# A change to a kernel

A Trainium2 kernel in raw Bass. Each change is traced through the code before it is run; then its result is given, and at the end why.

## The inputs

From the reference program:

~~~python
D_MODEL = 1024
BATCH = 1
SEQ = 2048
DEPTH = 1
DEC_BATCH = 1
DEC_SEQ = 64
PAST_LEN = 512
CHUNK = 64
EPS = 1e-6
GLA_HEADS = 4
GLA_DK = 64
GLA_DV = 128
GLA_KW = GLA_HEADS * GLA_DK
GLA_VW = GLA_HEADS * GLA_DV
GLA_RANK = 16
GLA_TAU = 16.0
POOL_WINDOWS = (2, 4, 8, 16)
POOL_GROUPS = 4
POOL_GW = 128
POOL_W = POOL_GROUPS * POOL_GW
POOL_BUF = 15
GDN_HEADS = 4
GDN_DK = 128
GDN_DV = 128
GDN_KW = GDN_HEADS * GDN_DK
GDN_VW = GDN_HEADS * GDN_DV
CONV_W = 4
GDN_CONV_CH = 2 * GDN_KW + GDN_VW
N_BRANCH = 3
SPLIT_SIZES = (GLA_KW, GLA_KW, GLA_VW, GLA_RANK, GLA_VW,
               POOL_W, POOL_W,
               GDN_CONV_CH, GDN_HEADS, GDN_HEADS, GDN_VW,
               N_BRANCH * D_MODEL)
D_IN = sum(SPLIT_SIZES)
kernel_name = 'hybrid_gla_pool_gdn_stream_step'
_drawn_inputs = setup_inputs
def setup_inputs(seed: int = 0) -> dict:
    key = jax.random.key(seed)
    ks = jax.random.split(key, 24)
    f32 = jnp.float32
    def nrm(k, shape, scale):
        return jax.random.normal(k, shape, f32) * scale
    dt = jnp.exp(jax.random.uniform(ks[21], (DEPTH, GDN_HEADS), f32, math.log(1e-3), math.log(1e-1)))
    return {
        'x_prompt': nrm(ks[0], (BATCH, SEQ, D_MODEL), 1.0),
        'x_sample': nrm(ks[1], (DEC_BATCH, DEC_SEQ, D_MODEL), 1.0),
        'state_gla': nrm(ks[2], (DEPTH, DEC_BATCH, GLA_HEADS, GLA_DK, GLA_DV), 0.3),
        'state_gdn': nrm(ks[3], (DEPTH, DEC_BATCH, GDN_HEADS, GDN_DK, GDN_DV), 0.1),
        'cache_gdn_conv': nrm(ks[4], (DEPTH, DEC_BATCH, CONV_W - 1, GDN_CONV_CH), 1.0),
        'cache_pool': nrm(ks[5], (DEPTH, DEC_BATCH, POOL_BUF, POOL_W), 1.0),
        'norm_pre': 1.0 + nrm(ks[6], (DEPTH, D_MODEL), 0.05),
        'w_in': nrm(ks[7], (DEPTH, D_MODEL, D_IN), D_MODEL ** -0.5),
        'gla_wf2': nrm(ks[8], (DEPTH, GLA_RANK, GLA_KW), GLA_RANK ** -0.5),
        'gla_bf': nrm(ks[9], (DEPTH, GLA_KW), 0.1),
        'gla_norm': 1.0 + nrm(ks[10], (DEPTH, GLA_VW), 0.05),
        'gla_wo': nrm(ks[11], (DEPTH, GLA_VW, D_MODEL), GLA_VW ** -0.5),
        'pool_w': nrm(ks[12], (DEPTH, POOL_GROUPS, POOL_GW, POOL_GW), POOL_GW ** -0.5),
        'pool_scale': 1.0 + nrm(ks[13], (DEPTH, POOL_W), 0.1),
        'pool_wo': nrm(ks[14], (DEPTH, POOL_W, D_MODEL), POOL_W ** -0.5),
        'gdn_conv': nrm(ks[15], (DEPTH, CONV_W, GDN_CONV_CH), CONV_W ** -0.5),
        'gdn_a_log': jnp.log(jax.random.uniform(ks[16], (DEPTH, GDN_HEADS), f32, 1.0, 16.0)),
        'gdn_dt_bias': dt + jnp.log(-jnp.expm1(-dt)),
        'gdn_norm': 1.0 + nrm(ks[17], (DEPTH, GDN_VW), 0.05),
        'gdn_wo': nrm(ks[18], (DEPTH, GDN_VW, D_MODEL), GDN_VW ** -0.5),
        'w_out': nrm(ks[19], (DEPTH, D_MODEL, D_MODEL), D_MODEL ** -0.5),
        'norm_post': 1.0 + nrm(ks[20], (DEPTH, D_MODEL), 0.05),
    }
def setup_inputs(seed=0):
    import zlib
    import numpy as np
    out = dict(_drawn_inputs(seed))
    spreads = {}
    factors = {}
    for name, (base, spread) in spreads.items():
        noise = np.random.default_rng([zlib.crc32(name.encode()), seed]).standard_normal(out[name].shape)
        drawn = base * np.exp(spread * noise) if base else spread * noise
        out[name] = jnp.asarray(drawn.astype(out[name].dtype))
    for name, factor in factors.items():
        out[name] = (out[name] * factor).astype(out[name].dtype)
    return out
~~~

## The kernel

This version passes the check below. Parts that the changes do not touch are left out, as marked.

~~~python
from contextlib import ExitStack
import concourse.bass as bass
from concourse import mybir
F32 = mybir.dt.float32
F32R = mybir.dt.float32r
ALU = mybir.AluOpType
ACT = mybir.ActivationFunctionType
P = 128
DM = 1024
KD = DM // P
NP_ = 2048
NS_ = 64
NT = NP_ + NS_
TILES = 6
TW = NT // TILES
HEADS = 4
CHUNKS = NP_ // P
EPS = 1e-6
LEVELS = 7
ROW = 2144
POOL_HALO = 15
CONV_HALO = 3
C_IDENT = 0
# ... lines 24 to 26 left out
M_UPPER = 0
# ... lines 28 to 35 stand in the diff
F_POOL = F_SILU + 8
# ... lines 37 to 42 stand in the diff
A_CONV = A_POOL + 4
A_GATE = A_CONV + 12
R_GLA_Q, R_GLA_K, R_GLA_V = 0, 2, 4
R_LOGF = 8
# ... lines 47 to 53 left out
AT_F, AT_G, AT_B = 0, 32, 64
# ... lines 55 to 58 left out
class Held:
    def __init__(self, nc):
        self.nc, self.semaphores = nc, []
    def add(self, semaphore):
        self.semaphores.append(semaphore)
        return semaphore
    def __enter__(self):
        return self
# ... lines 67 to 72 stand in the diff
    tiles = CHUNKS + 1
    with ExitStack() as ctx, Held(nc) as held:
        def sb(name, shape, dt=F32):
            return ctx.enter_context(nc.sbuf_tensor(name, shape, dt))
        def sem(name):
            return held.add(nc.alloc_semaphore(name))
# ... lines 79 to 82 left out
        sums = sb("sums", [P, 2])
# ... lines 84 to 87 left out
        ident = consts[:, C_IDENT:C_IDENT + P]
# ... lines 89 to 98 left out
        with nc.Block() as block:
# ... lines 100 to 113 left out
            def _(act):
# ... lines 115 to 123 left out
                                         scale=-0.5).then_inc(rstd_ready, 1)
# ... lines 125 to 130 stand in the diff
                    statistics(i * 2 + 1, i, 1)
# ... lines 132 to 164 left out
            def _(pe):
# ... lines 166 to 173 left out
                with pe.Fori(1, CHUNKS // 2) as i:
                    for u in range(2):
                        pe.wait_ge(lo_ready, i * 2 + (u - 1))
# ... lines 177 to 183 stand in the diff
        def sem(name):
            return held.add(nc.alloc_semaphore(name))
# ... lines 186 to 188 left out
        X = sb("row_x", [P, 2, ROW])
        Y = sb("row_y", [P, 2, ROW])
        T = sb("row_t", [P, ROW])
# ... lines 192 to 208 left out
        dense_ready = sem("dense_ready")
        act_free = sem("act_free")
# ... lines 211 to 237 left out
        gate_stored = [sem("gate_stored0"), sem("gate_stored1")]
        feat, gates, outs = d["feat"], d["gates"], d["branch_out"]
        PARAMS = 12 * 16
        with nc.Block() as block:
            @block.gpsimd
            def _(pool):
                def split(i, f, p):
                    pool.wait_ge(w_landed[p], i * 16 + 16)
                    raw = w_raw[:, p].rearrange("p (k m) -> p k m", k=KD)
                    nc.gpsimd.tensor_tensor(w_hi[:, p], raw, zeros, ALU.add).then_inc(w_high, 1)
                    pool.wait_ge(w_high, f + 1)
                    nc.gpsimd.tensor_tensor(w_lo[:, p], raw, w_hi[:, p].bitcast(F32),
                                            ALU.subtract).then_inc(w_split, 1)
                nc.gpsimd.memset(zero[:, :], 0.0).then_inc(zero_set, 1)
# ... lines 252 to 263 stand in the diff
                    pe.wait_ge(w_split, f + 1)
# ... lines 265 to 328 left out
                    square_sums(i * 2 + 2)
# ... lines 330 to 336 stand in the diff
            def _(act):
                def tiles(f, write):
# ... lines 339 to 344 stand in the diff
                def special(t, tile):
                    mm = nc.scalar.copy(X[:, 0, t * TW:(t + 1) * TW], tile)
                    mm.then_inc(act_free, 1)
# ... lines 348 to 420 left out
                def norm_exp(j, q_scale):
# ... lines 422 to 425 left out
                    else:
                        nc.scalar.activation(T[:, 0:NT], T[:, 0:NT], ACT.Exp,
                                             scale=-0.5).then_inc(norm_ready, 1)
# ... lines 429 to 434 stand in the diff
                    for t in range(TILES):
                        act.wait_ge(dense_ready, j * TILES + (F_CONV * TILES + t + 1))
# ... lines 437 to 456 left out
# ... lines 457 to 464 stand in the diff
                act.wait_ge(qkv_stored[1], 6 * 16)
# ... lines 466 to 472 stand in the diff
            @block.vector
            def _(dve):
# ... lines 475 to 627 left out
                conv_silu(9, 0, last=True)
                conv(10, 1, 5 * 16)
# ... lines 630 to 635 stand in the diff
                    sp.dma_start(w_raw[:, p], d["w_in"][bass.ds(f, 1)].rearrange("a p n -> p (a n)")) \
# ... lines 637 to 693 left out
                store(feat[:, R_GDN_V + 3], Y[:, 0, 0:NT], qkv_ready, 12, qkv_stored[0])
                sp.dma_start(d["new_pool_prompt"], pool_out[:, 0]).then_inc(caches_stored, 16)
# ... lines 696 to 714 stand in the diff
            return ctx.enter_context(nc.sbuf_tensor(name, shape, dt))
# ... lines 716 to 721 stand in the diff
# ... lines 722 to 728 left out
        M = sb("M", [P, HEADS, P])
        M0 = sb("M0", [P, HEADS, P])
        X = sb("X", [P, HEADS, P])
        XT = sb("XT", [P, HEADS, P])
        XTb = sb("XTb", [P, HEADS, P])
        Z = sb("Z", [P, HEADS, P])
# ... lines 735 to 740 left out
        U = sb("U", [P, HEADS, P])
        state = sb("state", [P, HEADS, P])
        b_sum = sb("b_sum", [P, 2, P])
# ... lines 744 to 750 stand in the diff
        gla_state = sb("gla_state", [P, HEADS, P])
# ... lines 752 to 776 stand in the diff
        z_ready = held.add(nc.alloc_semaphore("z_ready"))
        z_taken = held.add(nc.alloc_semaphore("z_taken"))
        x_products = held.add(nc.alloc_semaphore("x_products"))
# ... lines 780 to 785 stand in the diff
        state_landed = held.add(nc.alloc_semaphore("state_landed"))
        state_stored = held.add(nc.alloc_semaphore("state_stored"))
# ... lines 788 to 794 stand in the diff
# ... lines 795 to 800 left out
        def half_of(h):
            return slice(64 * (h % 2), 64 * (h % 2) + 64)
        def levels_of(n):
            return n.bit_length() - 1
        with nc.Block() as block:
            @block.sync
# ... lines 807 to 812 stand in the diff
                    now(sp, "out_ready", c)
# ... lines 814 to 829 stand in the diff
                sp.dma_start(d["new_gdn_prompt"].rearrange("h d v -> d h v"), state[:, :, :]).then_inc(state_stored, 16)
                for h in range(HEADS):
                    sp.dma_start(d["new_gla_prompt"][h], gla_state[half_of(h), h]).then_inc(state_stored, 16)
# ... lines 833 to 840 left out
                for h in range(HEADS):
                    sp.dma_start(d["new_gla_sample"][h], gla_state[half_of(h), h]).then_inc(state_stored, 16)
# ... lines 843 to 848 stand in the diff
# ... lines 849 to 851 left out
            def _(pe):
                matmul, transpose = nc.tensor.matmul, nc.tensor.transpose
# ... lines 854 to 859 stand in the diff
# ... lines 860 to 862 left out
                    mm.then_inc(S["vt"], 1)
                    before(pe, "dSg_taken", c)
# ... lines 865 to 873 stand in the diff
                                    upper[0:n, 0:n], start=True, stop=True)
                    mm.then_inc(S["grow"], 1)
# ... lines 876 to 881 left out
                    for h in range(HEADS):
# ... lines 883 to 901 stand in the diff
                    mm.then_inc(S["R"], 1)
                    def pairs(h):
                        rows = half_of(h)
                        b = h // 2
                        if h == 0:
                            now(pe, "KF_ready", c)
                            now(pe, "QF_ready", c)
# ... lines 909 to 949 stand in the diff
                    for h in range(HEADS):
                        matmul(ring[1][:, h, 0:n], gla_v[0:n, h], gla_att[0:n, h, 0:n], start=True, stop=False)
# ... lines 952 to 955 left out
                    now(pe, "XTb_ready", c)
# ... lines 957 to 962 stand in the diff
# ... lines 963 to 970 left out
                    mm.then_inc(S["dS"], 1)
# ... lines 972 to 980 stand in the diff
# ... lines 981 to 983 left out
            def _(act):
                copy, activation = nc.scalar.copy, nc.scalar.activation
                def head_norm(c, n, which, ready, taken, done):
                    s = sq[which][:, :, 0:n]
                    now(act, ready, c)
                    activation(s, ring[which][:, :, 0:n], ACT.Ln, bias=eps[:, 0:1], scale=1.0 / P) \
# ... lines 990 to 995 stand in the diff
                    before(act, "R_taken", c)
                    copy(v_tok[0:n], ring[1][0:n]).then_inc(S["vt_taken"], 1)
                    now(act, "grow", c)
                    before(act, "dec_args", c)
                    copy(g_row[:, :, 0:n], ring[0][:, :, 0:n]).then_inc(S["grow_taken"], 1)
                    now(act, "grow_taken", c)
# ... lines 1002 to 1007 stand in the diff
# ... lines 1008 to 1015 left out
# ... lines 1016 to 1021 stand in the diff
                    before(act, "outg_ready", c)
# ... lines 1023 to 1035 stand in the diff
                tt = nc.gpsimd.tensor_tensor
                def chunk(c, i, p, n):
                    I = inputs[:, p]
                    def over_heads(x):
                        return x.rearrange("p (a b) -> p a b", a=1).to_broadcast([n, HEADS, n])
# ... lines 1041 to 1064 left out
                    for b in range(2):
                        last = tt(QF[:, :, b, 0:n], q[:, :, b].to_broadcast([P, LEVELS + 1, n]),
                                  F[:, 0:LEVELS + 1, b, 0:n], ALU.mult)
# ... lines 1068 to 1073 stand in the diff
                    tt(out_sb[0][:, :, 0:n], oz[0][:, :, 0:n], sq[0][:, :, 0:n], ALU.mult).then_inc(S["out_ready"], 1)
# ... lines 1075 to 1080 left out
            def _(dve):
                tt, stt, cp = nc.vector.tensor_tensor, nc.vector.scalar_tensor_tensor, nc.vector.tensor_copy
                def chunk(c, i, p, n):
                    I = inputs[:, p]
                    L = levels_of(n)
                    def over_heads(x, m=HEADS):
                        return x.rearrange("p (a b) -> p a b", a=1).to_broadcast([n, m, n])
# ... lines 1088 to 1140 left out
                    now(dve, "vt_taken", c)
# ... lines 1142 to 1167 stand in the diff
                        now(dve, name + "_squared", c)
# ... lines 1169 to 1208 left out
def branch_phase(nc, d):
    K = 12
    TT = 256
    TILES_B = NP_ // TT
    with ExitStack() as ctx, Held(nc) as held:
        def sb(name, shape, dt=F32):
            return ctx.enter_context(nc.sbuf_tensor(name, shape, dt))
        def sem(name):
            return held.add(nc.alloc_semaphore(name))
# ... lines 1218 to 1223 left out
        gate = sb("gate", [P, 2, 12, TT])
# ... lines 1225 to 1228 left out
        wo_landed = [sem("wo_landed0"), sem("wo_landed1")]
# ... lines 1230 to 1235 stand in the diff
        outs, gates = d["branch_out"], d["gates"]
# ... lines 1237 to 1239 left out
        with nc.Block() as block:
# ... lines 1241 to 1278 left out
            def _(act):
                def tile(t, i, p, n):
                    act.wait_ge(o_landed, t * 16 + 16)
# ... lines 1282 to 1287 stand in the diff
                def tile(t, i, p, n):
# ... lines 1289 to 1305 left out
            def _(dve):
                def low(t, p, n):
                    dve.wait_ge(o_high, t + 1)
                    nc.vector.tensor_tensor(o_lo[:, p, :, 0:n], o_raw[:, :, 0:n],
                                            o_hi[:, p, :, 0:n].bitcast(F32), ALU.subtract).then_inc(o_split, 1)
# ... lines 1311 to 1317 stand in the diff
                    nc.vector.tensor_tensor(prod[:, m % 2, :, 0:n], y[:, m % 2, 0:3, 0:n], g,
                                            ALU.mult).then_inc(y_gated, 1)
# ... lines 1320 to 1352 left out
def output_phase(nc, d):
    with ExitStack() as ctx, Held(nc) as held:
        def sb(name, shape, dt=F32):
            return ctx.enter_context(nc.sbuf_tensor(name, shape, dt))
        def sem(name):
            return held.add(nc.alloc_semaphore(name))
# ... lines 1359 to 1386 left out
        with nc.Block() as block:
# ... lines 1388 to 1418 left out
            def _(act):
# ... lines 1420 to 1424 left out
                def statistics(t, p, n):
# ... lines 1426 to 1433 left out
# ... lines 1434 to 1439 stand in the diff
# ... lines 1440 to 1495 left out
            def _(pool):
                def tile(t, i, p, n):
# ... lines 1498 to 1501 left out
                    nc.gpsimd.tensor_tensor(result[0:n, p], normed[0:n, p], x_in[0:n, p],
                                            ALU.add).then_inc(result_ready, 1)
                per_tile(pool, tile)
# ... lines 1505 to 1516 stand in the diff
    import numpy as np
# ... lines 1518 to 1520 left out
    row, col = i[:, None], i[None, :]
    c[:, C_IDENT:C_IDENT + P] = np.eye(P)
    c[:, C_ONES:C_ONES + P] = 1
    c[:, C_CNT:C_CNT + 16] = 1.0 / (1 + np.arange(16))
# ... lines 1525 to 1536 stand in the diff
    x = {k: np.asarray(v) for k, v in x.items()}
# ... lines 1538 to 1607 left out
~~~

## The check

Each version is built for the chip and then run in the instruction-level simulator with its race detector on. The run must end, and the outputs must be finite and agree with the reference within bounds. A version can fail by a data race, a semaphore race, a deadlock, NaN or inf, wrong values, a read of memory that it has not written, or a refusal by the build. The simulator fills memory that was never written with NaN and refuses most reads of bytes that still belong to an earlier tile.

## Change 1, to the kernel above

~~~diff
--- before.py
+++ after.py
@@ -28,8 +28,9 @@
 M_NEG = M_UPPER + P
 M_POS = M_NEG + P
 M_LOW = M_POS + P
-M_LOWT = M_LOW + LEVELS * P
-M_END = M_LOWT + (LEVELS + 1) * P
+M_PAIRS = M_LOW + P
+HALF = P // 2
+M_END = M_PAIRS + LEVELS * HALF
 F_SPECIAL = 0
 F_COPY = 1
 F_SILU = F_COPY + 8
@@ -37,6 +38,9 @@
 F_CONV = F_POOL + 8
 F_GATE = F_CONV + 12
 F_END = F_GATE + 24
+LATE_GATES = CHUNKS
+EARLY_GATES = 24 - LATE_GATES
+F_LATE = F_GATE + EARLY_GATES
 A_SPECIAL = 0
 A_COPY = 1
 A_POOL = A_COPY + 8
@@ -67,6 +71,14 @@
     def __exit__(self, *error):
         self.nc.clear_and_free_semaphores(self.semaphores)
         self.nc.all_engine_barrier()
+def use_log_exp_tables(nc):
+    nc.scalar.preload_act_table_set("natural_log_exp_and_others")
+def second_halves(x, s):
+    return x.rearrange("p h (m t) -> p h m t", t=2 * s)[:, :, :, s:2 * s]
+def first_halves(x, s):
+    return x.rearrange("p h (m t) -> p h m t", t=2 * s)[:, :, :, 0:s]
+def halves_packed(x, s):
+    return x.rearrange("p h (m t) -> p h m t", t=s)
 def column(tensor, n):
     return tensor[:, n:n + 1] if isinstance(n, int) else tensor[:, bass.ds(n, 1)]
 def norm_phase(nc, d, hi, lo, consts):
@@ -125,6 +137,7 @@
                 def high(t, u, n=P):
                     act.wait_ge(turned_ready, t + 1)
                     nc.scalar.copy(hi[:, :, bass.ds(t * P, n)], turned[:, u, :, 0:n]).then_inc(hi_ready, 1)
+                use_log_exp_tables(nc)
                 act.wait_ge(eps_set, 1)
                 statistics(0, 0, 0)
                 with act.Fori(0, CHUNKS // 2) as i:
@@ -177,7 +190,7 @@
                         turn(i * 2 + u, u)
                 pe.wait_ge(lo_ready, CHUNKS - 1)
                 turn(CHUNKS, 0)
-def project_phase(nc, d, hi, lo, consts):
+def project_phase(nc, d, hi, lo, h_all, consts):
     with ExitStack() as ctx, Held(nc) as held:
         def sb(name, shape, dt=F32):
             return ctx.enter_context(nc.sbuf_tensor(name, shape, dt))
@@ -252,12 +265,12 @@
                 pool.wait_ge(zero_set, 1)
                 split(0, 0, 0)
                 split(0, 1, 1)
-                with pool.Fori(1, F_END // 2) as i:
+                with pool.Fori(1, F_LATE // 2) as i:
                     for p in range(2):
                         pool.wait_ge(dense_ready, i * (2 * TILES) + (p - 1) * TILES)
                         split(i, i * 2 + p, p)
-                pool.wait_ge(dense_ready, (F_END - 2) * TILES)
-                split(F_END // 2, F_END - 1, 0)
+                pool.wait_ge(dense_ready, (F_LATE - 2) * TILES)
+                split(F_LATE // 2, F_LATE - 1, 0)
             @block.tensor
             def _(pe):
                 def project(f, p, own, before):
@@ -330,7 +343,7 @@
                 conv_project(8, 1)
                 square_sums(7)
                 conv_project(9, 0)
-                with pe.Fori(0, 13) as i:
+                with pe.Fori(0, 1 + EARLY_GATES // 2) as i:
                     conv_project(i * 2 + 10, 1)
                     conv_project(i * 2 + 11, 0)
             @block.scalar
@@ -339,6 +352,7 @@
                     for t in range(TILES):
                         act.wait_ge(dense_ready, f * TILES + (t + 1))
                         write(t, dense[:, t % 2, 0:TW])
+                use_log_exp_tables(nc)
                 act.wait_ge(params_landed, PARAMS)
                 nc.scalar.activation(small[AT_G:AT_G + 4, S_NEGA:S_NEGA + 1],
                                      small[AT_G:AT_G + 4, S_NEGA:S_NEGA + 1], ACT.Exp).then_inc(act_done, 1)
@@ -429,6 +443,7 @@
                 def conv_slot(j, p, normed=None, square=True):
                     write = conv_block(p)
                     if normed is not None:
+                        use_log_exp_tables(nc)
                         for t in range(TILES):
                             norm_logs(j - 2, t)
                     at_least(act, conv_ready, j - 1)
@@ -457,8 +472,7 @@
                 conv_slot(11, 0, square=False)
                 def gate_block(i, f, p):
                     def write(t, tile):
-                        nc.scalar.activation(Y[:, p, t * TW:(t + 1) * TW], tile,
-                                             ACT.Sigmoid).then_inc(act_free, 1)
+                        nc.scalar.copy(Y[:, p, t * TW:(t + 1) * TW], tile).then_inc(act_free, 1)
                     tiles(f, write)
                 act.wait_ge(qkv_ready, 11)
                 conv_sigmoid(11, 0)
@@ -466,7 +480,7 @@
                 gate_block(0, F_GATE, 1)
                 act.wait_ge(qkv_stored[0], 6 * 16)
                 gate_block(0, F_GATE + 1, 0)
-                with act.Fori(1, 12) as i:
+                with act.Fori(1, EARLY_GATES // 2) as i:
                     for p in (1, 0):
                         act.wait_ge(gate_stored[p], i * 16)
                         gate_block(i, i * 2 + (F_GATE + 1 - p), p)
@@ -630,6 +644,11 @@
                 conv_silu(10, 1, last=True)
                 conv(11, 0, 5 * 16)
                 conv_silu(11, 0, last=True)
+                for t in range(TILES):
+                    dve.wait_ge(dense_ready, (F_LATE - 1) * TILES + t + 1)
+                    cols = slice(t * TW, (t + 1) * TW)
+                    nc.vector.tensor_tensor(h_all[:, :, cols], hi[:, :, cols].bitcast(F32),
+                                            lo[:, :, cols].bitcast(F32), ALU.add)
             @block.sync
             def _(sp):
                 def load(i, f, p):
@@ -696,19 +715,19 @@
                 sp.dma_start(d["new_pool_sample"], pool_out[:, 1]).then_inc(caches_stored, 16)
                 sp.dma_start(d["new_conv_prompt"], conv_out[:, 0]).then_inc(caches_stored, 16)
                 sp.dma_start(d["new_conv_sample"], conv_out[:, 1]).then_inc(caches_stored, 16)
-                with sp.Fori(0, 10) as i:
+                with sp.Fori(0, EARLY_GATES // 2 - 2) as i:
                     for p in (1, 0):
                         load_next(i * 2 + (F_GATE + 3 - p), p)
                         sp.wait_ge(act_free, i * (2 * TILES) + (A_GATE + 2 - p) * TILES)
                         sp.dma_start(gates[:, bass.ds(i * 2 + (1 - p), 1)].rearrange("p a n -> p (a n)"),
                                      Y[:, p, 0:NT]).then_inc(gate_stored[p], 16)
-                for n in range(20, 24):
+                for n in range(EARLY_GATES - 4, EARLY_GATES):
                     p = 1 - n % 2
                     store(gates[:, n], Y[:, p, 0:NT], act_free, (A_GATE + n + 1) * TILES, gate_stored[p])
                 sp.wait_ge(caches_stored, 4 * 16)
                 for p in range(2):
-                    sp.wait_ge(gate_stored[p], 12 * 16)
-def chunk_phase(nc, d, consts):
+                    sp.wait_ge(gate_stored[p], EARLY_GATES // 2 * 16)
+def chunk_phase(nc, d, consts, h_all):
     UPDATES = 2 * (LEVELS - 1) - 1
     with ExitStack() as ctx, Held(nc) as held:
         def sb(name, shape, dt=F32):
@@ -716,6 +735,8 @@
         def bank(name, shape=(P, HEADS, P)):
             return ctx.enter_context(nc.psum_tensor(name, list(shape), F32))
         masks = sb("masks", [P, M_END])
+        gate_w = sb("gate_w", [P, 2, KD, P])
+        gate_row = sb("gate_row", [P, 2, TW])
         eps = sb("chunk_eps", [P, 1])
         inputs = sb("inputs", [P, 2, R_END, P])
         decay_beta = sb("decay_beta", [P, 2, HEADS])
@@ -744,7 +765,7 @@
         F = sb("F", [P, LEVELS + 2, 2, P])
         KF = sb("KF", [P, LEVELS + 1, 2, P])
         QF = sb("QF", [P, LEVELS + 1, 2, P])
-        masked = sb("masked", [P, LEVELS + 1, P])
+        masked = sb("masked", [P, HEADS, LEVELS, HALF])
         gla_att = sb("gla_att", [P, HEADS, P])
         gla_v = sb("gla_v", [P, HEADS, P])
         gla_k = sb("gla_k", [P, 2, P])
@@ -752,25 +773,28 @@
         sq = [sb("sq_gdn", [P, HEADS, P]), sb("sq_gla", [P, HEADS, P])]
         oz = [sb("oz_gdn", [P, HEADS, P]), sb("oz_gla", [P, HEADS, P])]
         out_sb = [sb("out_gdn", [P, HEADS, P]), sb("out_gla", [P, HEADS, P])]
-        z_bank = bank("z_bank")
-        xt_bank = bank("xt_bank")
-        x_bank = bank("x_bank")
-        pair_bank = bank("pair_bank", (P, LEVELS + 1, P))
+        z_bank = bank("z_bank", (P, 512))[:, 0:HEADS * HALF].rearrange("p (h t) -> p h t", h=HEADS)
+        both_banks = bank("x_and_xt_bank", (P, 2, HEADS, HALF))
+        xt_bank, x_bank = both_banks[:, 0], both_banks[:, 1]
+        pair_bank = bank("pair_bank", (P, 8, HALF))
+        gate_bank = bank("gate_bank", (P, 2, 512))
         ring = [bank("ring0"), bank("ring1"), bank("ring2")]
         ident = consts[:, C_IDENT:C_IDENT + P]
         ones = consts[:, C_ONES:C_ONES + P]
         upper = masks[:, M_UPPER:M_UPPER + P]
-        ITEMS = ("gbt", "gcol", "vt", "kt", "grow", "KK", "QK", "vtg", "m0t", "R", "kdtg", "Og", "U", "O", "dS",
+        level_masks = masks[:, M_PAIRS:M_END].rearrange("p (l t) -> p l t", t=HALF)
+        ITEMS = ("gbt", "gcol", "vt", "kt", "grow", "KK", "QK", "vtg", "diag", "m0t", "R", "kdtg", "Og", "U", "O", "dS",
                  "dSg", "SSQ", "SSQg")
         PE_ = ITEMS
         DVE_ = ("gb_taken", "gcol_taken", "kt_taken", "KK_taken", "QK_taken", "m0t_taken", "R_taken",
                 "O_scaled", "Og_scaled", "dS_taken", "dSg_taken", "b_ready", "F_diffs", "KF_ready",
-                "XTb_ready", "gla_att_ready", "dcol_diff")
+                "XTb_ready", "dcol_diff",
+                "diag_taken")
         ACT_ = ("vt_taken", "grow_taken", "e_row_ready", "d_col_ready", "dec_qk_ready", "dec_kk_ready",
                 "vtg_taken", "kdtg_taken", "U_taken", "F_abs", "F_ready", "O_squared", "Og_squared", "SSQ_taken",
                 "SSQg_taken", "rs_ready", "rsg_ready")
         POOL_ = ("diff_ready", "dec_args", "M0_ready", "X_ready", "k_dec_ready", "q_dec_ready", "QF_ready",
-                 "out_ready", "outg_ready")
+                 "gla_att_ready", "out_ready", "outg_ready")
         EARLY = {"SSQ_taken", "SSQg_taken", "dSg_taken", "dSg", "dS_taken", "O", "Og", "out_ready", "outg_ready",
                  "R_taken", "dec_args", "KK_taken", "QK_taken", "QF_ready", "q_dec_ready", "kdtg"}
         S = {n: held.add(nc.alloc_semaphore(n)) for n in PE_ + DVE_ + ACT_ + POOL_}
@@ -780,6 +804,11 @@
         x_updated = held.add(nc.alloc_semaphore("x_updated"))
         pairs_ready = held.add(nc.alloc_semaphore("pairs_ready"))
         pairs_masked = held.add(nc.alloc_semaphore("pairs_masked"))
+        att_added = held.add(nc.alloc_semaphore("att_added"))
+        gate_w_landed = [held.add(nc.alloc_semaphore(f"gate_w_landed{p}")) for p in range(2)]
+        gate_ready = held.add(nc.alloc_semaphore("gate_ready"))
+        gate_taken = held.add(nc.alloc_semaphore("gate_taken"))
+        gate_stored = [held.add(nc.alloc_semaphore(f"late_gate_stored{p}")) for p in range(2)]
         in_landed = [held.add(nc.alloc_semaphore(f"in_landed{p}")) for p in range(2)]
         masks_landed = held.add(nc.alloc_semaphore("masks_landed"))
         eps_ready = held.add(nc.alloc_semaphore("eps_ready"))
@@ -788,7 +817,7 @@
         state_zero = held.add(nc.alloc_semaphore("state_zero"))
         out_stored = held.add(nc.alloc_semaphore("out_stored"))
         outg_stored = held.add(nc.alloc_semaphore("outg_stored"))
-        feat, outs = d["feat"], d["branch_out"]
+        feat, outs, gates = d["feat"], d["branch_out"], d["gates"]
         def now(eng, name, c):
             eng.wait_ge(S[name], c + (2 if name in EARLY else 1))
         def before(eng, name, c):
@@ -807,6 +836,16 @@
             def _(sp):
                 def load(c, p, n=P):
                     sp.dma_start(inputs[:, p, :, 0:n], feat[:, :, bass.ds(c * P, n)]).then_inc(in_landed[p], 16)
+                def load_gate_w(block, p):
+                    sp.dma_start(gate_w[:, p].rearrange("p k m -> p (k m)"),
+                                 d["w_in"][bass.ds(block + F_LATE, 1)].rearrange("a p n -> p (a n)")) \
+                        .then_inc(gate_w_landed[p], 16)
+                def store_gates(c):
+                    for t in range(TILES):
+                        sp.wait_ge(gate_taken, c * TILES + (t + 3))
+                        sp.dma_start(gates[:, bass.ds(c + EARLY_GATES, 1), t * TW:(t + 1) * TW]
+                                     .rearrange("p a n -> p (a n)"), gate_row[:, t % 2]) \
+                            .then_inc(gate_stored[t % 2], 16)
                 def store(c, n=P):
                     now(sp, "outg_ready", c)
                     sp.dma_start(outs[:, 0:4, bass.ds(c * P, n)], out_sb[1][:, :, 0:n]).then_inc(outg_stored, 16)
@@ -814,16 +853,24 @@
                     sp.dma_start(outs[:, 8:12, bass.ds(c * P, n)], out_sb[0][:, :, 0:n]).then_inc(out_stored, 16)
                 sp.sem_inc(out_stored, 16)
                 sp.sem_inc(outg_stored, 16)
+                for q in range(2):
+                    sp.sem_inc(gate_stored[q], 16)
                 load(0, 0)
+                load_gate_w(0, 0)
                 sp.dma_start(masks[:, :], d["masks"]).then_inc(masks_landed, 16)
                 load(1, 1)
+                load_gate_w(1, 1)
                 with sp.Fori(0, CHUNKS // 2 - 1) as i:
                     for p in range(2):
                         c = i * 2 + p
+                        store_gates(c)
+                        load_gate_w(i * 2 + (p + 2), p)
                         store(c)
                         load(i * 2 + (p + 2), p)
+                store_gates(CHUNKS - 2)
                 store(CHUNKS - 2)
                 load(CHUNKS, 0, NS_)
+                store_gates(CHUNKS - 1)
                 store(CHUNKS - 1)
                 now(sp, "dS_taken", CHUNKS - 1)
                 now(sp, "dSg_taken", CHUNKS - 1)
@@ -843,6 +890,8 @@
                 sp.wait_ge(state_stored, 10 * 16)
                 sp.wait_ge(out_stored, 16 * (CHUNKS + 2))
                 sp.wait_ge(outg_stored, 16 * (CHUNKS + 2))
+                for q in range(2):
+                    sp.wait_ge(gate_stored[q], 16 * (LATE_GATES * TILES // 2 + 1))
             def per_chunk(eng, chunk):
                 with eng.Fori(0, CHUNKS // 2) as i:
                     chunk(i * 2, i, 0, P)
@@ -854,6 +903,21 @@
                 def chunk(c, i, p, n):
                     I = inputs[:, p]
                     L = levels_of(n)
+                    sample = isinstance(c, int) and c == CHUNKS
+                    steps = [0]
+                    def gate_products(count):
+                        for g in range(steps[0], 0 if sample else steps[0] + count):
+                            t, k = g // KD, g % KD
+                            if g == 0:
+                                pe.wait_ge(gate_w_landed[p], i * 16 + 16)
+                            if k == 0:
+                                pe.wait_ge(gate_taken, c * TILES + (t + 1))
+                            mm = matmul(gate_bank[:, t % 2, 0:TW], gate_w[:, p, k],
+                                        h_all[:, k, t * TW:(t + 1) * TW], start=(k == 0), stop=(k == KD - 1))
+                            if k == KD - 1:
+                                mm.then_inc(gate_ready, 1)
+                        steps[0] += count
+                    gate_products(4)
                     pe.wait_ge(in_landed[p], i * 16 + 16)
                     before(pe, "SSQ_taken", c)
                     transpose(ring[0][0:n, 0], I[:, R_GB, 0:n], ident).then_inc(S["gbt"], 1)
@@ -865,9 +929,11 @@
                     for h in range(HEADS):
                         mm = transpose(ring[2][0:n, h], I[:, R_GDN_K + h, 0:n], ident)
                     mm.then_inc(S["kt"], 1)
+                    gate_products(2)
                     now(pe, "gb_taken", c)
                     matmul(ring[0][0:n, 1, 0:HEADS], upper[0:n, 0:n], decay_beta[0:n, 0, :],
                            start=True, stop=True).then_inc(S["gcol"], 1)
+                    gate_products(2)
                     now(pe, "gcol_taken", c)
                     for h in range(HEADS):
                         mm = matmul(ring[0][:, h, 0:n], decay_beta[0:n, 0, h:h + 1].to_broadcast([n, P]),
@@ -883,19 +949,22 @@
                         mm = matmul(ring[2][0:n, h, 0:n], I[:, R_GDN_K + h, 0:n], I[:, R_GDN_Q + h, 0:n],
                                     start=True, stop=True)
                     mm.then_inc(S["QK"], 1)
+                    gate_products(2)
                     now(pe, "grow_taken", c)
                     for h in range(HEADS):
                         mm = transpose(ring[0][0:n, h], I[:, R_GLA_V + h, 0:n], ident)
                     mm.then_inc(S["vtg"], 1)
+                    gate_products(6)
                     now(pe, "M0_ready", c)
                     now(pe, "KK_taken", c)
                     for h in range(HEADS):
                         mm = transpose(ring[1][0:n, h, 0:n], M0[0:n, h, 0:n], ident[0:n, 0:n])
                     mm.then_inc(S["m0t"], 1)
+                    gate_products(2)
                     now(pe, "QK_taken", c)
                     now(pe, "k_dec_ready", c)
                     before(pe, "dS_taken", c)
-                    if isinstance(c, int) and c == CHUNKS:
+                    if sample:
                         pe.wait_ge(state_landed, 5 * 16)
                     for h in range(HEADS):
                         mm = matmul(ring[2][0:n, h], k_dec[:, h, 0:n], state[:, h], start=True, stop=True)
@@ -909,41 +978,54 @@
                             pe.wait_ge(pairs_masked, c * HEADS + 1)
                         else:
                             pe.wait_ge(pairs_masked, c * HEADS + h + 1)
-                        matmul(pair_bank[0:n, 0, 0:n], I[rows, R_GLA_K + b, 0:n], I[rows, R_GLA_Q + b, 0:n],
-                               start=True, stop=True)
                         for l in range(L):
-                            mm = matmul(pair_bank[0:n, l + 1, 0:n], KF[rows, l, b, 0:n], QF[rows, l + 1, b, 0:n],
+                            s = 1 << l
+                            mm = matmul(halves_packed(pair_bank[0:n, l:l + 1, 0:n // 2], s)[:, 0],
+                                        KF[rows, l, b, 0:n], second_halves(QF[rows, l + 1, b:b + 1, 0:n], s)[:, 0],
                                         start=True, stop=True)
                         mm.then_inc(pairs_ready, 1)
+                    def own_pairs():
+                        now(pe, "vtg_taken", c)
+                        for h in range(HEADS):
+                            rows, b = half_of(h), h // 2
+                            mm = matmul(ring[0][0:n, h, 0:n], I[rows, R_GLA_K + b, 0:n], I[rows, R_GLA_Q + b, 0:n],
+                                        start=True, stop=True)
+                        mm.then_inc(S["diag"], 1)
                     def key_turns():
-                        now(pe, "vtg_taken", c)
+                        now(pe, "diag_taken", c)
                         for b in range(2):
                             mm = transpose(ring[0][0:n, b], KF[:, LEVELS, b, 0:n], ident)
                         mm.then_inc(S["kdtg"], 1)
-                    between = {0: lambda: pairs(0), 1: lambda: pairs(1), 2: lambda: pairs(2),
+                    between = {0: lambda: (own_pairs(), pairs(0)), 1: lambda: pairs(1), 2: lambda: pairs(2),
                                3: lambda: pairs(3), 4: key_turns}
                     for l in range(1, L):
+                        s = 1 << l
+                        gate_products(2)
                         if l == 1:
                             now(pe, "m0t_taken", c)
                             now(pe, "X_ready", c)
                         else:
                             pe.wait_ge(x_updated, c * UPDATES + 2 * (l - 1))
                         for h in range(HEADS):
-                            mm = matmul(z_bank[0:n, h, 0:n], M[0:n, h, 0:n], XT[0:n, h, 0:n], start=True, stop=True)
+                            mm = matmul(halves_packed(z_bank[0:n, h:h + 1, 0:n // 2], s)[:, 0], M[0:n, h, 0:n],
+                                        second_halves(XT[0:n, h:h + 1, 0:n], s)[:, 0], start=True, stop=True)
                         mm.then_inc(z_ready, 1)
                         if l - 1 in between:
                             between[l - 1]()
+                        gate_products(1)
                         pe.wait_ge(z_taken, c * (LEVELS - 1) + l)
                         for h in range(HEADS):
-                            mm = matmul(xt_bank[0:n, h, 0:n], X[0:n, h, 0:n], Z[0:n, h, 0:n],
-                                        start=True, stop=True)
+                            mm = matmul(halves_packed(xt_bank[0:n, h:h + 1, 0:n // 2], s)[:, 0], X[0:n, h, 0:n],
+                                        second_halves(Z[0:n, h:h + 1, 0:n], s)[:, 0], start=True, stop=True)
                         if l < L - 1:
                             for h in range(HEADS):
-                                mm = matmul(x_bank[0:n, h, 0:n], Z[0:n, h, 0:n], X[0:n, h, 0:n],
+                                mm = matmul(halves_packed(x_bank[0:n, h:h + 1, 0:n // 2], s)[:, 0],
+                                            Z[0:n, h, 0:n], first_halves(X[0:n, h:h + 1, 0:n], s)[:, 0],
                                             start=True, stop=True)
                         mm.then_inc(x_products, 1)
                     if L - 1 < 5:
                         key_turns()
+                    gate_products(4)
                     now(pe, "gla_att_ready", c)
                     now(pe, "m0t_taken", c)
                     before(pe, "dSg_taken", c)
@@ -957,6 +1039,7 @@
                     for h in range(HEADS):
                         mm = matmul(ring[2][0:n, h], XTb[0:n, h, 0:n], rhs[0:n, h], start=True, stop=True)
                     mm.then_inc(S["U"], 1)
+                    gate_products(3)
                     now(pe, "kdtg_taken", c)
                     now(pe, "q_dec_ready", c)
                     now(pe, "U_taken", c)
@@ -972,9 +1055,11 @@
                     for h in range(HEADS):
                         mm = matmul(ring[2][:, h], gla_k[0:n, h // 2], gla_v[0:n, h], start=True, stop=True)
                     mm.then_inc(S["dSg"], 1)
+                    gate_products(3)
                     now(pe, "O_scaled", c)
                     now(pe, "O_squared", c)
                     matmul(ring[0][:, :, 0:n], ones, sq[0][:, :, 0:n], start=True, stop=True).then_inc(S["SSQ"], 1)
+                    gate_products(2)
                     now(pe, "dS_taken", c)
                     matmul(ring[1][:, :, 0:n], ones, sq[1][:, :, 0:n], start=True, stop=True).then_inc(S["SSQg"], 1)
                 pe.wait_ge(masks_landed, 16)
@@ -990,6 +1075,12 @@
                         .then_inc(S[taken], 1)
                     now(act, taken, c)
                     activation(s, s, ACT.Exp, scale=-0.5).then_inc(S[done], 1)
+                def gates_out(c, t):
+                    if isinstance(c, int) and c == CHUNKS:
+                        return
+                    act.wait_ge(gate_ready, c * TILES + (t + 1))
+                    act.wait_ge(gate_stored[t % 2], c * (TILES // 2 * 16) + (t // 2 + 1) * 16)
+                    copy(gate_row[:, t % 2], gate_bank[:, t % 2, 0:TW]).then_inc(gate_taken, 1)
                 def chunk(c, i, p, n):
                     L = levels_of(n)
                     now(act, "vt", c)
@@ -1002,6 +1093,7 @@
                     before(act, "dS_taken", c)
                     before(act, "q_dec_ready", c)
                     activation(e_row[:, :, 0:n], g_row[:, :, 0:n], ACT.Exp).then_inc(S["e_row_ready"], 1)
+                    gates_out(c, 0)
                     now(act, "dcol_diff", c)
                     activation(d_col[0:n], d_col[0:n], ACT.Exp).then_inc(S["d_col_ready"], 1)
                     now(act, "dec_args", c)
@@ -1016,6 +1108,8 @@
                     now(act, "vtg", c)
                     before(act, "dSg", c)
                     copy(gla_v[0:n], ring[0][0:n]).then_inc(S["vtg_taken"], 1)
+                    for t in range(1, 4):
+                        gates_out(c, t)
                     now(act, "kdtg", c)
                     copy(gla_k[0:n], ring[0][0:n, 0:2]).then_inc(S["kdtg_taken"], 1)
                     now(act, "Og", c)
@@ -1023,13 +1117,17 @@
                     activation(sq[1][:, :, 0:n], ring[1][:, :, 0:n], ACT.Square).then_inc(S["Og_squared"], 1)
                     now(act, "U", c)
                     copy(U[0:n], ring[2][0:n]).then_inc(S["U_taken"], 1)
+                    gates_out(c, 4)
                     now(act, "O", c)
                     before(act, "out_ready", c)
                     activation(sq[0][:, :, 0:n], ring[0][:, :, 0:n], ACT.Square).then_inc(S["O_squared"], 1)
                     head_norm(c, n, 0, "SSQ", "SSQ_taken", "rs_ready")
+                    gates_out(c, 5)
                     head_norm(c, n, 1, "SSQg", "SSQg_taken", "rsg_ready")
+                use_log_exp_tables(nc)
                 act.wait_ge(eps_ready, 1)
                 preload(act, ACT_)
+                act.sem_inc(gate_taken, 2)
                 per_chunk(act, chunk)
             @block.gpsimd
             def _(pool):
@@ -1068,6 +1166,18 @@
                     last.then_inc(S["QF_ready"], 1)
                     tt(q_dec[:, :, 0:n], I[:, R_GDN_Q:R_GDN_Q + 4, 0:n], e_row[:, :, 0:n],
                        ALU.mult).then_inc(S["q_dec_ready"], 1)
+                    now(pool, "diag_taken", c)
+                    pool.wait_ge(pairs_masked, c * HEADS + (HEADS + 1))
+                    L = levels_of(n)
+                    for l in range(L):
+                        s = 1 << l
+                        own = second_halves(gla_att[0:n, :, 0:n], s)
+                        ins = tt(own, own, halves_packed(masked[0:n, :, l, 0:n // 2], s), ALU.add)
+                        if l < L - 1:
+                            ins.then_inc(att_added, 1)
+                            pool.wait_ge(att_added, c * (LEVELS - 1) + (l + 1))
+                        else:
+                            ins.then_inc(S["gla_att_ready"], 1)
                     now(pool, "rs_ready", c)
                     now(pool, "O_scaled", c)
                     pool.wait_ge(out_stored, c * 16 + 16)
@@ -1142,26 +1252,30 @@
                     tt(rhs[0:n], v_tok[0:n], ring[2][0:n], ALU.subtract).then_inc(S["R_taken"], 1)
                     def take_pairs(h):
                         dve.wait_ge(pairs_ready, c * HEADS + h + 1)
-                        lt = masks[0:n, M_LOWT:M_END].rearrange("p (l t) -> p l t", t=P)[:, 0:L + 1, 0:n]
-                        tt(masked[0:n, 0:L + 1, 0:n], pair_bank[0:n, 0:L + 1, 0:n], lt,
-                           ALU.mult).then_inc(pairs_masked, 1)
-                        dve.wait_ge(pairs_masked, c * HEADS + h + 2)
-                        last = nc.vector.tensor_reduce(
-                            gla_att[0:n, h, 0:n], masked[0:n, 0:L + 1, 0:n].rearrange("p l t -> p t l"),
-                            mybir.AxisListType.X, ALU.add)
-                        if h == HEADS - 1:
-                            last.then_inc(S["gla_att_ready"], 1)
+                        tt(masked[0:n, h, 0:L, 0:n // 2], pair_bank[0:n, 0:L, 0:n // 2],
+                           level_masks[0:n, 0:L, 0:n // 2], ALU.mult).then_inc(pairs_masked, 1)
                     for l in range(1, L):
+                        s = 1 << l
+                        if l < L - 1:
+                            nc.vector.memset(first_halves(Z[0:n, :, 0:n], s), 0.0)
                         dve.wait_ge(z_ready, c * (LEVELS - 1) + l)
-                        lt = masks[0:n, M_LOWT + (l + 1) * P:M_LOWT + (l + 1) * P + n]
-                        tt(Z[0:n, :, 0:n], z_bank[0:n, :, 0:n], over_heads(lt), ALU.mult).then_inc(z_taken, 1)
+                        level = level_masks[0:n, l:l + 1, 0:n // 2].to_broadcast([n, HEADS, n // 2])
+                        tt(second_halves(Z[0:n, :, 0:n], s), halves_packed(z_bank[0:n, :, 0:n // 2], s),
+                           halves_packed(level, s), ALU.mult).then_inc(z_taken, 1)
+                        if l == 1:
+                            now(dve, "diag", c)
+                            tt(gla_att[0:n, :, 0:n], ring[0][0:n, :, 0:n], over_heads(ident[0:n, 0:n]),
+                               ALU.mult).then_inc(S["diag_taken"], 1)
                         if l <= HEADS:
                             take_pairs(l - 1)
                         dve.wait_ge(x_products, c * (LEVELS - 1) + l)
-                        tt(XT[0:n, :, 0:n], XT[0:n, :, 0:n], xt_bank[0:n, :, 0:n], ALU.subtract).then_inc(x_updated, 1)
+                        new = second_halves(XT[0:n, :, 0:n], s)
+                        tt(new, new, halves_packed(xt_bank[0:n, :, 0:n // 2], s),
+                           ALU.subtract).then_inc(x_updated, 1)
                         if l < L - 1:
-                            tt(X[0:n, :, 0:n], X[0:n, :, 0:n], x_bank[0:n, :, 0:n], ALU.subtract) \
-                                .then_inc(x_updated, 1)
+                            new = first_halves(X[0:n, :, 0:n], s)
+                            tt(new, new, halves_packed(x_bank[0:n, :, 0:n // 2], s),
+                               ALU.subtract).then_inc(x_updated, 1)
                     dve.wait_ge(x_updated, c * UPDATES + 2 * (L - 1) - 1)
                     tt(XTb[0:n, :, 0:n], XT[0:n, :, 0:n], per_token(beta, n), ALU.mult).then_inc(S["XTb_ready"], 1)
                     def scale_outputs(name, which, z):
@@ -1230,6 +1344,7 @@
         wo_high, wo_split = sem("wo_high"), sem("wo_split")
         o_landed, o_high, o_split = sem("o_landed"), sem("o_high"), sem("o_split")
         gate_landed = [sem("gate_landed0"), sem("gate_landed1")]
+        gates_open = sem("gates_open")
         y_ready, y_gated = sem("y_ready"), sem("y_gated")
         part_ready, merged_ready = sem("part_ready"), sem("merged_ready")
         merged_stored = [sem("merged_stored0"), sem("merged_stored1")]
@@ -1282,6 +1397,10 @@
                     if not (isinstance(t, int) and t < 2):
                         act.wait_ge(y_ready, (t - 1) * KD)
                     nc.scalar.copy(o_hi[:, p, :, 0:n], o_raw[:, :, 0:n]).then_inc(o_high, 1)
+                    for half in range(2):
+                        act.wait_ge(gate_landed[half], t * 16 + 16)
+                        g = gate[:, half, :, 0:n]
+                        nc.scalar.activation(g, g, ACT.Sigmoid).then_inc(gates_open, 1)
                 per_tile(act, tile)
             @block.tensor
             def _(pe):
@@ -1311,7 +1430,7 @@
                 def gated(t, m, n):
                     dve.wait_ge(y_ready, t * KD + (m + 1))
                     if m % 4 == 0:
-                        dve.wait_ge(gate_landed[m // 4], t * 16 + 16)
+                        dve.wait_ge(gates_open, t * 2 + (m // 4 + 1))
                     if not (isinstance(t, int) and t == 0 and m < 2):
                         dve.wait_ge(merged_ready, t * KD + (m - 1))
                     g = gate[:, m // 4, 3 * (m % 4):3 * (m % 4) + 3, 0:n]
@@ -1434,6 +1553,7 @@
                     act.wait_ge(log_ready, t + 1)
                     nc.scalar.activation(stat[0:n, p, 2:3], stat[0:n, p, 1:2], ACT.Exp,
                                          scale=-0.5).then_inc(rstd_ready, 1)
+                use_log_exp_tables(nc)
                 act.wait_ge(eps_set, 1)
                 high(0, 0, 0, P)
                 high(1, 0, 1, P)
@@ -1505,12 +1625,14 @@
 def program(nc, d):
     with ExitStack() as ctx:
         consts = ctx.enter_context(nc.sbuf_tensor("constants", [P, C_END], F32))
+        h_offset = nc.sbuf_base
+        h_all = nc.alloc_sbuf_tensor_at("h_all", [P, KD, NT], F32, offset=h_offset)
+        hi = ctx.enter_context(nc.sbuf_tensor("h_hi", [P, KD, NT], F32R))
         with ExitStack() as early:
-            hi = early.enter_context(nc.sbuf_tensor("h_hi", [P, KD, NT], F32R))
             lo = early.enter_context(nc.sbuf_tensor("h_lo", [P, KD, NT], F32R))
             norm_phase(nc, d, hi, lo, consts)
-            project_phase(nc, d, hi, lo, consts)
-        chunk_phase(nc, d, consts)
+            project_phase(nc, d, hi, lo, h_all, consts)
+        chunk_phase(nc, d, consts, h_all)
     branch_phase(nc, d)
     output_phase(nc, d)
 def shape_constants():
@@ -1525,12 +1647,12 @@
     m[:, M_UPPER:M_UPPER + P] = row <= col
     m[:, M_NEG:M_NEG + P] = np.where(row <= col, 0, -1e30)
     m[:, M_POS:M_POS + P] = np.where(row > col, 0, 1e30)
-    m[:, M_LOWT:M_LOWT + P] = np.eye(P)
     for n in range(LEVELS):
         s = 1 << n
         low = (row // (2 * s) == col // (2 * s)) & (row // s % 2 == 1) & (col // s % 2 == 0)
-        m[:, M_LOW + n * P:M_LOW + (n + 1) * P] = low
-        m[:, M_LOWT + (n + 1) * P:M_LOWT + (n + 2) * P] = low.T
+        if n == 0:
+            m[:, M_LOW:M_LOW + P] = low
+        m[:, M_PAIRS + n * HALF:M_PAIRS + (n + 1) * HALF] = low.T[:, i // s % 2 == 1]
     return c, m
 def laid_out(x):
     import numpy as np
~~~

### Trace

1. The hunks, in order.
- Masks: `M_PAIRS`, `HALF` = 64, `M_END` shrinks; `shape_constants` packs the level masks.
- `LATE_GATES` = 16, `EARLY_GATES` = 8, `F_LATE` = 37 + 8 = 45.
- New helpers: `use_log_exp_tables`, `second_halves`, `first_halves`, `halves_packed`.
- `project_phase` takes `h_all`; pool, pe, act and sp loops are shortened; `gate_block` copies instead of Sigmoid.
- New dve loop in `project_phase` writes `h_all` = `hi` + `lo`.
- `chunk_phase`: `gate_w`, `gate_row`, reshaped `masked`, new PSUM layout, semaphores `diag`, `diag_taken`, `att_added`, `gate_w_landed`, `gate_ready`, `gate_taken`, `gate_stored`.
- sp: `load_gate_w`, `store_gates`. pe: `gate_products`, `own_pairs`, half-width level matmuls. act: `gates_out`. pool: adds into `gla_att`. dve: `memset` of `Z`, half-width updates.
- `branch_phase`: Sigmoid in place on `gate`, semaphore `gates_open`.
- `program`: `h_all` placed at `nc.sbuf_base`, then `hi` allocated.

2. Shortened project loops. F_COPY 1, F_SILU 9, F_POOL 17, F_CONV 25, F_GATE 37. Pool splits blocks 0, 1, then i = 1..21 gives 2..43, then `F_LATE - 1` = 44. PE runs i = 0..4, last `conv_project(19, 0)`, block 25 + 19 = 44. Act writes gates 0, 1, then i = 1..3 gives 2..7. SP stores gates 0..3 in its loop and 4..7 in the tail, 4 per slot, and waits 4 × 16. `load_next` ends at argument F_GATE + 5, where the old loop ended at F_GATE + 21, a shift of 16. All four engines agree.

3. Where `h_all` lives. `h_offset = nc.sbuf_base` is taken just before `hi` is allocated, and both are [P, 8, 2112] of 4 bytes, 67,584 bytes per partition. So `h_all` overlays `hi`, which now stays allocated through `chunk_phase`. Can the dve add overwrite `hi` while PE still reads it? `dve.wait_ge(dense_ready, (F_LATE - 1) * TILES + t + 1)` is 265 for t = 0 and 270 for t = 5, the count after the last block's tile t. That tile's matmuls are the last readers of those columns, so this wait orders the overwrite. The add carries no increment; its readers come after `self.nc.all_engine_barrier()`. How the simulator treats two names on one range is not printed.

4. PSUM layout. `z_bank` 1 bank, `both_banks` 2 × 4 × 64 × 4 = 2048 bytes, 1 bank, `pair_bank` 8 × 64 × 4 = 2048, 1 bank, `gate_bank` 2 banks, `ring` 3 banks: 8 of 8. `xt_bank` and `x_bank` share a bank. DVE reads both after `x_products`, which follows the last matmul of both groups; PE rewrites them after `z_taken` of the next level, raised by a later DVE instruction. Every matmul there has `start=True, stop=True`, so cleared bits harm no sum.

5. Gate product count. Outside the level loop: 4+2+2+2+6+2 = 18 before, 4+3+3+2 = 12 after; six levels × 3 = 18. Total 48 = 6 × 8. Tiles end at g = 7, 15, 23, 31, 39, 47. With `act.sem_inc(gate_taken, 2)`, the wait `c * TILES + (t + 1)` for global tile G = 6c + t needs copy G − 2 done, the last user of that bank. Tile 3 starts at level 3 and needs copy 1, tile 4 at level 5 needs copy 2, tile 5 after U needs copy 3. Act reaches `gates_out` 1..3 after `vtg`, and tile 3 ends in level 5 without needing `kdtg_taken`. Copy 4 precedes `O`; tile 4 ends at g = 39 in the `gate_products(4)` before Og. No cycle appears.

6. Gate stores. `store_gates` waits `c * TILES + (t + 3)`: copy G done. Act's wait for c = 0: t = 0, 1 need 16 (the preload), t = 2, 3 need 32, t = 4, 5 need 48; c = 1, t = 0 needs 64. One DMA per semaphore is in flight. Final value 16 × (48 + 1) matches. `load_gate_w(c + 2, p)` follows `store_gates(c)`, whose last wait implies all 48 matmuls of chunk c have read `gate_w[:, p]`.

7. `own_pairs`. The new matmuls are `matmul(ring[0][0:n, h, 0:n], I[rows, R_GLA_K + b, 0:n], I[rows, R_GLA_Q + b, 0:n], ...)` with `rows = half_of(h)`. For h = 0 the operands start at partition 0, for h = 1 at 64, h = 2 at 0, h = 3 at 64. The Trainium skill, page "TensorE: Matmul & The Clock Gate", states that the row tile is set by the operands' start partition and that matmuls in distinct row groups run concurrently. `ring[0]` is 4 × 128 × 4 = 2048 bytes, one bank, and all four outputs cover partitions 0:128. Does anything separate h = 0 from h = 1? The loop holds no wait; only the last matmul increments `diag`. The Trainium skill, page "PSUM — Partial Sum Buffer", states that different row tiles may not write one bank at once, that software must synchronise them, and that doing so raises the collision error. This is a bank conflict in chunk 0, level 1, and in every chunk.

8. Did the removed code have the same shape? The old diagonal product sat inside `pairs(h)`, all of whose matmuls use one head's rows, and the next head waited on `pairs_masked >= c * HEADS + h + 1`. That wait still separates heads in `pair_bank`, but `own_pairs` moved the diagonal product out from behind it.

9. `ring[0]` handoff around it. `now(pe, "vtg_taken", c)` precedes the writes, DVE reads after `now(dve, "diag", c)`, and `key_turns` waits `diag_taken`. These neighbours are ordered.

10. The `Z` memset. `nc.vector.memset(first_halves(Z...), 0.0)` for level l follows `dve.wait_ge(x_products, ...)` of level l − 1, so PE has finished reading `Z`. It has no increment of its own; PE relies on `z_taken` from the next DVE instruction. At level 2 it overwrites columns 2, 3 that the level 1 `tt` wrote, after that round trip through PE. At the last level only second halves are read.

11. Pool adds. `pairs_masked >= c * 4 + 5` with the preload of 1 implied by PE's waits means four heads are masked; `att_added` chains the six in-place adds, 6 per chunk. Sample chunk: L = 6, waits 97..101. DVE's next write of `masked` follows PE's `gla_att_ready` wait.

12. Branch phase. Act waits `gate_landed[half]`, applies Sigmoid, and DVE waits `gates_open >= 2t + half + 1`. The lines that reload `gate` and the order of `low` and `gated` are left out. All 24 gates are now stored raw, consistent with the removed Sigmoid.

13. Forecast. The counts close and no deadlock shows in the printed lines. The fault met on every run is step 7: four back-to-back matmuls alternating row tiles 0 and 64 into the single bank `ring[0]` with no semaphore between them. The overlay of `h_all` on `hi` is a lesser risk that the printed lines do not decide. The expected failure is a PSUM bank conflict reported as a data race.

Verdict before the run: it fails with a data race (chance of passing: 22 in 100).

### Result

The version failed with a data race.

~~~text
PsumBankConflict: PSUM bank conflict (core 0): PE WRITE(ring0) and the earlier PE WRITE(ring0) both use PSUM bank 5, partitions 0-31, and nothing orders them: the earlier instruction is PE instruction #6759 and engine PE is only synchronized with PE instructions through #6746. PSUM collision: two Tensor Engine matmuls from different row tiles (stationary operands at SBUF partitions 0 and 64, tiling mode 64x128) write the same PSUM bank quadrant (partitions 0-127 and 0-127) without ordering. The PE array runs different row tiles of one tiling mode concurrently; on trn2 this is NRT error 1004 (PSUM_COLLISION) at 4 or more fp32 columns per matmul and silently wrong sums at 1-2 columns.
Prior Instruction I-6261 :  PE Matmult wait:S[vtg_taken]>=R[PE_tmp_6181] out=[dt.float32@ring0_set:[[512, 128], [1, 128]]] in=[dt.float32@inputs_set:[[7936, 64], [1, 128]], dt.float32@inputs_set+256:[[7936, 64], [1, 128]]] start_tensor_calc=True stop_tensor_calc=True tile_size=(64, 128) tile_position=(0, 0) 
Current Instruction I-6262 :  PE Matmult out=[dt.float32@ring0_set+128:[[512, 128], [1, 128]]] in=[dt.float32@inputs_set+507904:[[7936, 64], [1, 128]], dt.float32@inputs_set+508160:[[7936, 64], [1, 128]]] start_tensor_calc=True stop_tensor_calc=True tile_size=(64, 128) tile_position=(64, 0) 
~~~

## Trying a fix

Step 7 already found this. I-6261 is head 0 of `own_pairs`, tile position (0, 0); I-6262 is head 1, position (64, 0), written 128 columns further in `ring0`. The repair here completes one row tile before the other starts: heads 0 and 2, one semaphore wait, then heads 1 and 3. The other head loop over `half_of(h)`, `pairs`, keeps its waits.

~~~diff
--- before.py
+++ after.py
@@ -806,4 +806,5 @@
         pairs_masked = held.add(nc.alloc_semaphore("pairs_masked"))
         att_added = held.add(nc.alloc_semaphore("att_added"))
+        diag_low = held.add(nc.alloc_semaphore("diag_low"))
         gate_w_landed = [held.add(nc.alloc_semaphore(f"gate_w_landed{p}")) for p in range(2)]
         gate_ready = held.add(nc.alloc_semaphore("gate_ready"))
@@ -987,8 +988,11 @@
                     def own_pairs():
                         now(pe, "vtg_taken", c)
-                        for h in range(HEADS):
+                        for h in (0, 2, 1, 3):
                             rows, b = half_of(h), h // 2
                             mm = matmul(ring[0][0:n, h, 0:n], I[rows, R_GLA_K + b, 0:n], I[rows, R_GLA_Q + b, 0:n],
                                         start=True, stop=True)
+                            if h == 2:
+                                mm.then_inc(diag_low, 1)
+                                pe.wait_ge(diag_low, c + 1)
                         mm.then_inc(S["diag"], 1)
                     def key_turns():
~~~

Heads 0 and 2 share row tile 0, so head 2's completion covers both before head 1 starts; head 3 then ends the group and still raises `diag`. `diag_low` rises once per chunk, sample included, so `c + 1` matches, and it depends only on matmuls already issued, so no deadlock. The remaining risk is a later fault that this early stop hid, in the pool additions, the gate stores or `gates_open`; the counts recounted there close. Chance of passing: 75 in 100.

The patched version passed the check.

The run confirms that completing heads 0 and 2 before heads 1 and 3 removes the conflict; the patched version was not run on a chip. The patch cures the fault. It gives up the overlap of the two row tiles, and `pairs(0)` also stands behind the new wait. "The other head loop over `half_of(h)`" is inexact: `pairs` is called for one head at a time, between the levels, and is no loop over heads; the sync block has two printed head loops that use `half_of(h)`, both of them DMA stores.

## Why change 1 failed

The deciding rule is in the Trainium skill, "PSUM — Partial Sum Buffer": different row tiles must not write one bank × quadrant at once, and software must order them. Before change 1 the diagonal product stood inside `pairs(h)`, where the `pairs_masked` wait separated the heads.

A chip would be harmed: that page reports error 1004 from 4 fp32 columns upward, and these matmuls write 128, or 64 in the sample chunk.

The trace in hindsight. Step 7 decided it, with the right pair and rule; bank 5 fits step 4's count of 1 + 1 + 1 + 2 banks before `ring0`. Step 11 is false in "the six in-place adds": `levels_of(128)` is 7, so a full chunk has seven adds and six `att_added` increments; the sample chunk has six and five.

Step 2 rested on the left-out body of `conv_project`, step 3 on left-out readers of `hi`, step 11 on an inferred preload of `pairs_masked`, step 12 on left-out reload lines. The second risk, `h_all` overlaying `hi`, stands unchanged in the patched version, as does the `Z` memset without an increment; the check accepts both, and neither is run on a chip.

To carry over. When matmuls with operands at different start partitions, here 0 and 64, are gathered into one loop or moved out from behind a wait, check whether their outputs share a PSUM bank and quadrant. If they do, and the matmuls run in one tiling mode, they conflict unless one row tile's matmuls are ordered before the other's: a wait on the completion of one row tile's matmuls or an explicit drain cures it, and so does giving each row tile its own bank.
